# A change to a kernel

A Trainium2 kernel in raw Bass. Each change is traced through the code before it is run; then its result is given, and at the end why.

## The inputs

From the reference program:

~~~python
D_MODEL = 1024
BATCH = 1
SEQ = 256
DEPTH = 2
PLE_DIM = 256
D_FF = 2816
EPS = 1e-6
ROPE_THETA = 10000.0
RET_THETA = 10000.0
N_NORMS = 7
A_HEADS = 4
A_DK = 128
A_DV = 128
A_CHUNK = 64
B_Q_HEADS = 8
B_KV_HEADS = 2
B_HEAD_DIM = 64
B_WINDOW = 128
B_BLOCK = 128
C_HEADS = 4
C_DK = 256
C_DV = 512
C_CHUNK = 128
N_EVEN = (DEPTH + 1) // 2
N_ODD = DEPTH // 2
A_KW = A_HEADS * A_DK
A_VW = A_HEADS * A_DV
B_QW = B_Q_HEADS * B_HEAD_DIM
B_KW = B_KV_HEADS * B_HEAD_DIM
EVEN_SPLITS = [A_KW, 2 * A_KW, 2 * A_KW + A_VW, 2 * A_KW + 2 * A_VW, 2 * A_KW + 2 * A_VW + B_QW,
               2 * A_KW + 2 * A_VW + B_QW + B_KW]
EVEN_IN = 2 * A_KW + 2 * A_VW + B_QW + 2 * B_KW
EVEN_OUT = A_VW + B_QW
C_KW = C_HEADS * C_DK
C_VW = C_HEADS * C_DV
ODD_SPLITS = [C_KW, 2 * C_KW, 2 * C_KW + C_VW]
ODD_IN = 2 * C_KW + 2 * C_VW
ODD_OUT = C_VW
GRID_W = 64
CTX_LEN = 256
N_MIXERS = 3
POOL_WINDOWS = (2, 4, 8, 16)
POOL_GROUPS = 4
POOL_GW = D_MODEL // POOL_GROUPS
HEAD_DIM = 128
def setup_inputs(seed=0):
    out = dict(first_inputs(seed))
    for name, value in second_inputs(seed + 1).items():
        if name != "x":
            out[name + "_2"] = value
    return out
def setup_inputs(seed=0):
    import zlib
    import numpy as np
    out = dict(_drawn_inputs(seed))
    spreads = {}
    factors = {'hgrn_lb': 5.278,
     'ctx_2': 8.0,
     'ada_b_2': 2.848,
     'norm_g_2': 8.0,
     'pool_scale_2': 8.0,
     'attn_q_g_2': 8.0,
     'attn_k_g_2': 8.0,
     'final_g_2': 2.838}
    for name, (base, spread) in spreads.items():
        noise = np.random.default_rng([zlib.crc32(name.encode()), seed]).standard_normal(out[name].shape)
        drawn = base * np.exp(spread * noise) if base else spread * noise
        out[name] = __import__('jax').numpy.asarray(drawn.astype(out[name].dtype))
    for name, factor in factors.items():
        out[name] = (out[name] * factor).astype(out[name].dtype)
    return out
~~~

## The kernel

This version passes the check below. Parts that the changes do not touch are left out, as marked.

~~~python
from contextlib import ExitStack
import numpy as np
import concourse.bass as bass
from concourse import mybir
F32 = mybir.dt.float32
F32R = mybir.dt.float32r
I32 = mybir.dt.int32
ACT = mybir.ActivationFunctionType
ALU = mybir.AluOpType
AX_X = mybir.AxisListType.X
P = 128
D = 1024
KT = D // P
SEQ = 256
MT = SEQ // P
SLAB = 2048
NSLOT = 3
EPS = 1e-6
D_FF = 2816
FFN_STEPS = D_FF // 256
MLP_H = 4096
MLP_STEPS = MLP_H // 512
# ... lines 23 to 65 left out
class Ring:
# ... lines 67 to 71 left out
    def take(self):
        self.next += 1
        return self.back(1)
# ... lines 75 to 80 left out
def build(nc, T, out):
    with ExitStack() as ctx:
        def sb(name, shape, dt=F32):
            return ctx.enter_context(nc.sbuf_tensor(name, shape, dt))
        sems = {}
        def S(name):
            if name not in sems:
                sems[name] = ctx.enter_context(nc.semaphore(name))
            return sems[name]
# ... lines 90 to 92 left out
        h_lat = sb("h_lat", [P, MT, D])
        h_ctx = sb("h_ctx", [P, MT, D])
        xt_hi = sb("xt_hi", [P, KT, SEQ], F32R)
        xt_lo = sb("xt_lo", [P, KT, SEQ], F32R)
        ht_hi = sb("ht_hi", [P, 4, SEQ], F32R)
        ht_lo = sb("ht_lo", [P, 4, SEQ], F32R)
# ... lines 99 to 101 left out
        arena = sb("arena", [P, 15360])
        tmp = sb("tmp", [P, 2048])
        gain = sb("gain", [P, D])
# ... lines 105 to 110 left out
        mod = sb("mod", [P, 2, 2, 2, KT])
        rope_cos = sb("rope_cos", [P, MT, 160])
        rope_sin = sb("rope_sin", [P, MT, 160])
        ssq = sb("ssq", [P, 4, MT])
        rstd = sb("rstd", [P, 4, MT])
# ... lines 116 to 122 stand in the diff
        ident = const[:, C_IDENT:C_TRI]
        def acc(m):
            return ps[:, 2 * m:2 * m + 2, :].rearrange("p b n -> p (b n)")
        def bank(b):
            return ps[:, b, :]
        def region(a, *shape):
            n = int(np.prod(shape))
            names = "abcde"[:len(shape)]
            spec = f"p ({' '.join(names)}) -> p {' '.join(names)}"
            return arena[:, a:a + n].rearrange(spec, **dict(zip(names, shape)))
        def cut(ap, *shape):
            names = "abcde"[:len(shape)]
            spec = f"p ({' '.join(names)}) -> p {' '.join(names)}"
            return ap.rearrange(spec, **dict(zip(names, shape)))
# ... lines 137 to 163 left out
        junk = arena[:, 14336:15360]
# ... lines 165 to 209 left out
        xn_c = region(5632, MT, D)
        xn_l = region(10240, MT, D)
        PAD = 8
        A = region(8192, 2, SEQ + 2 * PAD)
        B = region(8736, 2, SEQ + 2 * PAD)
        C = region(9280, 2, SEQ + 2 * PAD)
# ... lines 216 to 221 stand in the diff
        kT_a = region(2048, 2, 4, SEQ)
        qT_a = cut(tmp[:], 8, SEQ)
        rope_tab = (region(4096, 4, MT, 64), region(9728, 4, MT, 64))
        rope_t = region(5632, 2, 256)
        YCK = region(7680, MT, 512)
# ... lines 227 to 231 left out
        final_g = table[:]
# ... lines 233 to 245 left out
        def _(sp):
            sp.dma_start(const[:, 0:C_TRI], T["const_tab"][:, 0:C_TRI]).then_inc(S("ident_in"), 16)
            sp.dma_start(h_lat[:, 0], T["x"][0, 0:P]).then_inc(S("x_in0"), 16)
            def first_tables():
                sp.dma_start(h_lat[:, 1], T["x"][0, P:2 * P]).then_inc(S("x_in1"), 16)
                sp.dma_start(const[:, C_TRI:C_END], T["const_tab"][:, C_TRI:C_END]).then_inc(S("const_in"), 16)
                sp.dma_start(pos_i[:], T["positions"][0].rearrange("(m p) -> p m", p=P),
                             allow_slow_non_contiguous=True).then_inc(S("pos_in"), 16)
            ring = Ring()
# ... lines 255 to 308 left out
            def mlp(l):
                w1, w2 = T["mlp_w1_2"][l], T["mlp_w2_2"][l]
                def step(i):
                    load(block4(w1, 0, (i + 1) * 512))
                    load(block4(w1, 1, (i + 1) * 512))
                    load(wide(w2, 4 * i))
                    load(wide(w2, 4 * i + 2))
                load(block4(w1, 0, 0))
                load(block4(w1, 1, 0))
                ring.loop(sp, MLP_STEPS - 1, 4, step)
                load(wide(w2, 4 * MLP_STEPS - 4))
                load(wide(w2, 4 * MLP_STEPS - 2))
            ffn(0, 0)
            sp.dma_start(h_ctx[:], T["ctx_2"][0].rearrange("(m p) d -> p m d", p=P)).then_inc(S("ctx_in"), 16)
# ... lines 323 to 330 left out
            mlp(0)
            for c in (2, 3, 2, 0, 1, 3):
                for half in range(2):
                    load(block4(T["attn_w_qkv_2"][0], half, 512 * c))
            for j in range(4):
# ... lines 336 to 344 stand in the diff
            n = {k: 0 for k in ("x", "x2", "epi", "pj", "xn", "mlp")}
            def three(dst, a_hi, a_lo, slot, c0, width, start, stop):
                hi, lo = w_hi[:, slot, c0:c0 + width], w_lo[:, slot, c0:c0 + width]
                pe.matmul(dst, a_hi, hi, start=start, stop=False)
                pe.matmul(dst, a_hi, lo, start=False, stop=False)
                return pe.matmul(dst, a_lo, hi, start=False, stop=stop)
            def slab(slot, uses, half):
                pe.wait_ge(S(f"lo{slot}"), 2 * uses - 1 + half)
# ... lines 353 to 355 left out
            def x_fill(m, b0=6):
                for b in range(2):
                    if n["epi"]:
                        pe.wait_ge(S("h_upd"), 4 * n["epi"] - 3 + 2 * m + b)
# ... lines 360 to 368 left out
            def up_first(out0, sig0):
                f = n["x"]
                slots = (ring.take(), ring.take())
# ... lines 372 to 385 left out
            def up(out0, sig0):
# ... lines 387 to 399 left out
            def add_rows(a_hi, a_lo, k0, first, final, out0=0, sig0="acc0"):
                slot, uses = ring.take()
                for k in range(2):
                    slab(slot, uses, k)
                    for m in range(MT):
# ... lines 405 to 408 left out
                        if final and k == 1 and m == 0:
                            last.then_inc(S(sig0), 1)
                    last.then_inc(S(f"used{slot}"), 1)
            def tile_rows(m, slot, a_hi, a_lo, k0, k, first=False, final=False, b0=None):
                for h in range(2):
                    last = three(bank((2 * m if b0 is None else b0) + h), a_hi[:, k0 + k, m * P:(m + 1) * P],
                                 a_lo[:, k0 + k, m * P:(m + 1) * P], slot, k * 1024 + h * 512, 512, first, final)
                if m:
                    last.then_inc(S(f"used{slot}"), 1)
                return last
            def last_rows(k0, a_hi=xt_hi, a_lo=xt_lo, fill=True):
                slots = (ring.take(), ring.take())
                for m in range(MT):
                    for k in range(4):
                        slot, uses = slots[k // 2]
                        if m == 0:
                            slab(slot, uses, k % 2)
                        elif k == 3 and fill:
                            x_fill(0)
                        last = tile_rows(m, slot, a_hi, a_lo, k0 + k // 2 * 2, k % 2, final=k == 3)
# ... lines 429 to 434 stand in the diff
            def hidden(tag, j, tiles):
                pe.wait_ge(S(tag + "h1"), 2 * j + 2)
                for b in range(tiles // 2):
                    for k in range(2):
                        for m in range(MT):
                            c = (2 * b + k) * P
                            last = turn(ps[:, 6 + b, k * SEQ + m * P:k * SEQ + (m + 1) * P], h1[:, m, c:c + P])
                    last.then_inc(S(tag + "ht_ps"), 1)
# ... lines 443 to 468 left out
            def gate_row(l, part, v, halves, b0):
                pe.wait_ge(S("mod_set"), l + 1)
                for half in halves:
                    for k in range(4):
                        g = ada_of(l, part, v)[:, 4 * half + k:4 * half + k + 1].to_broadcast([P, P])
                        last = pe.matmul(ps[:, b0 + half, k * P:(k + 1) * P], g, ident, start=True, stop=True)
                    last.then_inc(S("gate_ps"), 1)
# ... lines 476 to 499 left out
            def ctx_job_read(i):
                if i == 0:
                    pe.wait_ge(S("gate_set"), 2)
# ... lines 503 to 506 left out
            def xn_fill(m, src, b0=6):
                for b in range(2):
                    if n["x2"]:
                        pe.wait_ge(S("x2_t"), 2 * n["x2"] - 1 + b)
                    for k in range(4):
                        c = (4 * b + k) * P
# ... lines 513 to 527 stand in the diff
                                     slot, k % 4 * 512, 512, k == 0, k == KT - 1)
                        if m and k % 2:
                            last.then_inc(S(f"used{slot}"), 1)
                    if m == 0:
                        last.then_inc(S(sig0), 1)
            def ffn(run, out0=4):
                base = FFN_STEPS * run
                ada = ADA_STEPS * run
                if out0 == 0:
                    pe.wait_ge(S("acc_free"), 4 * n["epi"] - 2)
# ... lines 538 to 541 left out
                if run == 3:
                    gate_row(0, 2, 1, (0,), 6)
                    pe.wait_ge(S("gate_set"), 1)
                def ht(i):
                    return ht_hi[:, 2 * (i % 2):2 * (i % 2) + 2], ht_lo[:, 2 * (i % 2):2 * (i % 2) + 2]
                for i in range(FFN_STEPS - 1):
# ... lines 548 to 550 left out
                    pe.wait_ge(S("f_ht"), base + i + 1)
# ... lines 552 to 569 left out
                pe.wait_ge(S("f_ht"), base + j + 1)
# ... lines 571 to 573 left out
                last.then_inc(S("acc0"), 1)
# ... lines 575 to 580 left out
                tile_rows(1, slot2, *ht(j), 0, 1, final=True)
            pe.wait_ge(S("ident_in"), 16)
            pe.wait_ge(S("vec_in"), 96)
            vec_rows = tmp[:, 0:384].rearrange("p (j n) -> p j n", j=3)
# ... lines 585 to 591 stand in the diff
            def even_chunk(c, width, jobs):
                if c >= 2:
                    pe.wait_ge(S("e_pa"), (1, 2, 3)[c - 2] if c < 5 else 3)
                    pe.wait_ge(S("e_pd"), (1, 2, 2, 3)[c - 2])
                out0 = 4 + 2 * (c % 2)
                per = 2048 // width
                if width == 512:
                    slots = (ring.take(), ring.take())
                else:
                    slots = (ring.take(),)
# ... lines 602 to 900 left out
            pe.wait_ge(S("y_lo"), 8)
# ... lines 902 to 910 stand in the diff
                        for b in range(2):
# ... lines 912 to 922 left out
                            if k == KT - 1 and b == 0:
                                last.then_inc(S("m_up0"), 1)
                        last.then_inc(S(f"used{slot}"), 1)
# ... lines 926 to 934 stand in the diff
                    job(i)
                    pe.wait_ge(S("m_ht"), 2 * (base + i) + 1)
                    add_rows(ht_hi, ht_lo, 0, i == 0, False)
                    pe.wait_ge(S("m_ht"), 2 * (base + i) + 2)
# ... lines 939 to 946 stand in the diff
                add_rows(ht_hi, ht_lo, 0, False, False)
                job(MLP_STEPS)
                pe.wait_ge(S("m_ht"), 2 * (base + MLP_STEPS))
                add_rows(ht_hi, ht_lo, 2, False, True)
# ... lines 951 to 957 stand in the diff
                elif i < 3:
                    if i == 1:
                        wait_xn()
                    for b in range(2):
                        pool_turn(xn_l, 2 * (i - 1) + b, 6 + b)
# ... lines 963 to 972 left out
            def lat_job_read(i):
                if i == 0:
                    pe.wait_ge(S("gate_set"), 4)
                elif i < 3:
                    pe.wait_ge(S("p_t"), 4 + 2 * i)
                elif i < 5:
                    pe.wait_ge(S("p_free"), 2 * i)
                elif i == 5:
# ... lines 981 to 987 stand in the diff
                elif i == 1:
                    gate_row(1, 2, 0, (0, 1), 6)
                elif i == 7:
# ... lines 991 to 994 left out
            def gate_job_read(i):
                if i < 2:
                    pe.wait_ge(S("gate_set"), 8 + 2 * i)
# ... lines 998 to 1045 left out
            pe.wait_ge(S("x2_lo"), 2 * n["x2"])
            up(4, "pj0")
            def lat_fill():
                wait_xn()
# ... lines 1050 to 1058 stand in the diff
            up(6, "pj0")
            pe.wait_ge(S("a_rope"), 1)
# ... lines 1061 to 1065 left out
            turn_heads(YQ[0], 0)
            chunk_free(5)
# ... lines 1068 to 1074 stand in the diff
            pe.wait_ge(S("a_rope"), 3)
            turn_heads(YQ[1], 4)
# ... lines 1077 to 1110 left out
            out_slots.append(ring.take())
            out_rows(0, 3).then_inc(S("acc0"), 1)
            n["epi"] += 1
# ... lines 1114 to 1132 stand in the diff
            n = {k: 0 for k in ("x", "x2", "sq", "epi", "pj", "gate", "pool", "mlp")}
            def split_half(slot, uses, half):
# ... lines 1135 to 1138 left out
                act.activation(w_hi[:, slot, c], raw[:, slot, c], ACT.Copy).then_inc(S(f"hi{slot}"), 1)
            def split(halves=(0, 1)):
                slot, uses = ring.back(1) if halves == (1,) else ring.take()
                for half in halves:
                    split_half(slot, uses, half)
            def squares_of(m, src, scale=1.0):
                if n["sq"] or m:
                    act.wait_ge(S("ssq"), 2 * n["sq"] + m)
                act.activation(junk, src, ACT.Square, scale=scale,
                               accum_out=ssq[:, n["sq"] % 4, m:m + 1]).then_inc(S("ssq"), 1)
                n["sq"] += m
# ... lines 1150 to 1152 left out
            def x_high(m, i0, i1, scale):
                t = slice(m * P, (m + 1) * P)
                base = 16 * n["x"] + 8 * m
                for i in range(i0, i1):
# ... lines 1157 to 1159 left out
                    else:
                        act.wait_ge(S("x_lo"), base + i - 1)
# ... lines 1162 to 1164 left out
            def x_high_as_is(m, b, b0=6):
                act.wait_ge(S("x_ps"), 4 * n["x"] + 2 * m + b + 1)
                act.activation(xt_hi[:, 4 * b:4 * b + 4, m * P:(m + 1) * P], cut(bank(b0 + b), 4, P),
                               ACT.Copy).then_inc(S("x_hi"), 4)
# ... lines 1169 to 1188 left out
            def gate_copy(dst, half, b):
                act.wait_ge(S("gate_ps"), n["gate"] + 1)
                n["gate"] += 1
                act.activation(dst[:, half * 512:(half + 1) * 512], bank(b), ACT.Copy).then_inc(S("gate_set"), 1)
            def xn_tile0(h, xn):
# ... lines 1194 to 1202 stand in the diff
                if n["pool"]:
                    act.wait_ge(S("pooled"), n["pool"])
# ... lines 1205 to 1212 left out
            def x2_turn(scale, bias, b0=6):
                i = n["x2"]
                n["x2"] += 1
                b = i % 2
                act.wait_ge(S("x2_ps"), i + 1)
                if i >= 2:
                    act.wait_ge(S("x2_lo"), i - 1)
                for k in range(4):
                    kt = 4 * b + k
                    last = act.activation(t_x[:, b, k, :], ps[:, b0 + b, k * P:(k + 1) * P], ACT.Identity,
                                          bias=bias[:, kt:kt + 1], scale=scale[:, kt:kt + 1])
                last.then_inc(S("x2_t"), 1)
# ... lines 1225 to 1227 left out
            def acc_when_done(m):
                if m == 0:
                    act.wait_ge(S("acc0"), n["epi"] + 1)
# ... lines 1231 to 1239 left out
            def ffn(run, out0=4):
                base = FFN_STEPS * run
# ... lines 1242 to 1254 left out
                def turned(i):
                    act.wait_ge(S("f_ht_ps"), base + i + 1)
                    act.activation(ht_hi[:, 2 * (i % 2):2 * (i % 2) + 2, :], cut(bank(6), 2, SEQ),
                                   ACT.Copy).then_inc(S("f_ht_hi"), 1)
# ... lines 1259 to 1338 left out
            def exps(buf, i0, i1, blk):
                for i in range(i0, i1):
                    c = blk * 8 + i
                    last = act.activation(buf[:, i, :], buf[:, i, :], ACT.Exp, bias=nm[:, c:c + 1],
                                          accum_out=sm[:, c:c + 1])
# ... lines 1344 to 1392 left out
            def o_squares(m):
                act.wait_ge(S("e_o"), m + 3)
                for h in range(4):
                    i = 4 * m + h
                    last = act.activation(o_junk[:, i, :], ps[:, 4 + m, h * P:(h + 1) * P], ACT.Square,
                                          accum_out=ssq_h[:, i:i + 1])
# ... lines 1399 to 1413 left out
            def ple(l):
# ... lines 1415 to 1426 left out
                if l:
                    mods = (scale_of(0, 1, 1), ada_of(0, 3, 1))
# ... lines 1429 to 1456 left out
            def o_squares(h):
                for m in range(MT):
# ... lines 1459 to 1462 left out
                    act.activation(cut(tmp[:], 4, 512)[:, i % 4], bank(2 * (h % 2) + m), ACT.Square,
                                   accum_out=ssq_h[:, 8 + i:9 + i]).then_inc(S("o_ssq"), 1)
# ... lines 1465 to 1498 left out
            def mlp(job, b0=4, last=False):
                base = MLP_STEPS * n["mlp"]
                n["mlp"] += 1
                def turned(j):
                    for half in range(2):
                        if j == base:
                            act.wait_ge(S("m_ht_ps"), 2 * j // MLP_STEPS + half + 1)
                        else:
                            act.wait_ge(S("m_h1"), 2 * j + half + 1)
                            wait_used(4 - half)
                        act.activation(ht_hi[:, 2 * half:2 * half + 2, :],
                                       cut(bank(6 + half) if j == base else h1[:, half, :], 2, SEQ),
                                       ACT.Copy).then_inc(S("m_ht_hi"), 1)
                def relu(j, k_back, b0=4):
                    for m in range(MT):
                        if m == 0:
                            act.wait_ge(S("m_up0"), j + 1)
                        else:
# ... lines 1517 to 1526 stand in the diff
                    relu(base + i + 1, 3)
                    job(i)
# ... lines 1529 to 1531 left out
                if not last:
                    job(MLP_STEPS - 1)
                    split()
                    split()
# ... lines 1536 to 1543 stand in the diff
                elif i < 3 and i > 0:
                    pool_in(0, 2 * i - 2, 6)
                    pool_in(0, 2 * i - 1, 7)
                elif i == 5:
# ... lines 1548 to 1550 left out
                    norm(h_lat, "h_upd", 4 * 9, xn_l)
                elif i == 7:
                    for _ in range(4):
                        x2_turn(scale_of(0, 1, 0), ada_of(0, 3, 0))
# ... lines 1555 to 1562 stand in the diff
                elif i == 1:
                    act.wait_ge(S("acc_free"), 4 * 9)
                    gate_copy(table, 0, 6)
                    gate_copy(table, 1, 7)
                elif i == 7:
# ... lines 1568 to 1574 stand in the diff
                for m in range(MT):
                    for h in range(4):
                        i = cols + 4 * m + h
                        last = act.activation(junk[:, (4 * m + h) * P:(4 * m + h) * P + P], y[:, m, h * P:(h + 1) * P], ACT.Square,
                                              accum_out=ssq_h[:, i:i + 1])
                last.then_inc(S("a_sq"), 1)
            def evict(c, to):
                act.wait_ge(S("pj0"), n["pj"] + c + 1)
                act.activation(to, bank(4 + 2 * (c % 2)), ACT.Copy).then_inc(S("pj_act"), 1)
# ... lines 1584 to 1588 left out
            def exps(b, js):
                for j in js:
                    c = 4 * b + j
                    act.wait_ge(S("a_mx"), b + 1)
                    act.activation(E[b % 2][:, j, :], bank(4 * (b % 2) + j), ACT.Exp, bias=anm[:, c:c + 1],
                                   scale=qsc[:, c:c + 1], accum_out=asm[:, c:c + 1]).then_inc(S("a_e"), 1)
            def turned_weights(b):
                for j in (0, 2):
                    act.wait_ge(S("a_pT"), 4 * b + j + 1)
                    act.activation(PT_a[b % 2][:, j], cut(bank(4 * (b % 2) + j), 4, P),
                                   ACT.Copy).then_inc(S("a_PTa"), 1)
            mods = (scale_of(1, 0, 0), ada_of(1, 0, 0))
            split()
            split()
            norm(h_lat, "h_upd", 4 * 10, xn_l)
            evict(0, YCK[:, 0])
            split()
# ... lines 1606 to 1617 stand in the diff
            head_squares(YK, 2, 24)
            act.wait_ge(S("qk_g_in"), 48)
# ... lines 1620 to 1650 left out
            split()
            mods = (scale_of(1, 1, 0), ada_of(1, 3, 0))
# ... lines 1653 to 1672 stand in the diff
            n = {k: 0 for k in ("x", "x2", "sq", "epi", "pj", "ple", "step", "pool", "y", "mlp")}
            TT = dve.tensor_tensor
            def step(ins):
                n["step"] += 1
                ins.then_inc(S("dve_step"), 1)
                dve.wait_ge(S("dve_step"), n["step"])
# ... lines 1679 to 1683 left out
            def split(halves=(0, 1)):
                slot, uses = ring.back(1) if halves == (1,) else ring.take()
                for half in halves:
                    split_half(slot, uses, half)
# ... lines 1688 to 1709 left out
                tile_product(m, half, acc(m), "acc_free")
# ... lines 1711 to 1722 left out
                tile_update(0, "acc_free", done)
# ... lines 1724 to 1730 left out
                tile_update(1, "acc_free", done)
# ... lines 1732 to 1738 left out
                tile_update(0, "acc_free", done)
# ... lines 1740 to 1745 left out
                tile_update(1, "acc_free", done)
# ... lines 1747 to 1812 left out
            def ffn(run, out0=4):
                base = FFN_STEPS * run
# ... lines 1815 to 1823 left out
                def ht_low(i):
                    dve.wait_ge(S("f_ht_hi"), base + i + 1)
                    half = slice(2 * (i % 2), 2 * (i % 2) + 2)
                    TT(ht_lo[:, half, :], cut(bank(6), 2, SEQ), ht_hi[:, half, :].bitcast(F32),
                       ALU.subtract).then_inc(S("f_ht"), 1)
                gated(base, out0)
                split()
                for i in range(FFN_STEPS - 1):
# ... lines 1832 to 1834 left out
                    gated(base + i + 1)
                    if run == 0 and i == 5:
                        top = tmp[:, 0:512]
# ... lines 1838 to 1844 stand in the diff
                        step(TT(lb, lb_in[:, 0], top, ALU.mult))
                        step(dve.tensor_scalar(homlb, lb, -0.5, 0.5, ALU.mult, ALU.add))
# ... lines 1847 to 1862 left out
                if run == 3:
                    xn_tile1(h_ctx, xn_c)
                ada_cols(run)
                if run % 2:
# ... lines 1867 to 1873 stand in the diff
            dve.wait_ge(S("silu_c"), 1)
            dve.wait_ge(S("s_zero"), 1)
# ... lines 1876 to 1905 left out
            def rope(c, h0, count):
# ... lines 1907 to 1910 left out
                x1, x2 = x[:, :, :, 0, :], x[:, :, :, 1, :]
# ... lines 1912 to 2079 left out
            def rope_odd(c):
# ... lines 2081 to 2083 left out
                x1, x2 = x[:, :, :, 0, :], x[:, :, :, 1, :]
# ... lines 2085 to 2151 left out
            def gated_products(m, gate):
                for half in range(2):
                    c = slice(512 * half, 512 * half + 512)
                    TT(cut(tmp[:], 2, MT, 512)[:, half, m], acc(m)[:, c], gate[:, c], ALU.mult).then_inc(S("acc_free"), 1)
            def gated_sums(m, h, upd):
                for half in range(2):
                    c = slice(512 * half, 512 * half + 512)
                    dve.wait_ge(S("acc_free"), 4 * n["epi"] + 2 * m + half + 1)
                    TT(h[:, m, c], h[:, m, c], cut(tmp[:], 2, MT, 512)[:, half, m], ALU.add).then_inc(S(upd), 1)
            def gated_add(m, h, gate, gates, upd, k_back):
                dve.wait_ge(S("gate_set"), gates)
                if m == 0:
                    dve.wait_ge(S("acc0"), n["epi"] + 1)
                else:
                    slot, uses = ring.back(k_back)
                    dve.wait_ge(S(f"used{slot}"), 2 * uses)
                gated_products(m, gate)
                gated_sums(m, h, upd)
                n["epi"] += m
            def mlp(job, b0=4, last=False):
                base = MLP_STEPS * n["mlp"]
                n["mlp"] += 1
                def squared_relu(j, b0=4):
                    for m in range(MT):
                        dve.wait_ge(S("m_relu"), 2 * j + m + 1)
                        if j > base:
                            dve.wait_ge(S("m_ht"), 2 * j + m - 1)
                        TT(h1[:, m, :], bank(b0 + m), relu_s[:, m, :], ALU.mult).then_inc(S("m_h1"), 1)
                def ht_low(j):
                    for half in range(2):
                        dve.wait_ge(S("m_ht_hi"), 2 * j + half + 1)
                        TT(ht_lo[:, 2 * half:2 * half + 2, :],
# ... lines 2184 to 2193 stand in the diff
                    squared_relu(base + i + 1)
                    job(i)
                    split()
                    split()
                ht_low(base + MLP_STEPS - 1)
                if not last:
                    job(MLP_STEPS - 1)
# ... lines 2201 to 2207 stand in the diff
                        pool_sums(xn_l, g)
                elif i in (3, 4):
                    dve.wait_ge(S("gate_set"), 4)
# ... lines 2211 to 2216 left out
                elif i == 7:
                    for _ in range(4):
                        x2_split()
            mlp(lat_job, b0=0)
# ... lines 2221 to 2232 stand in the diff
                slot, uses = ring.back(k_back)
                dve.wait_ge(S(f"used{slot}"), 2 * uses)
                dve.tensor_copy(to, bank(5 + 2 * (c % 2))).then_inc(S("pj_dve"), 1)
            def key_norm(y, cols, count):
                dve.wait_ge(S("rstd_h"), count)
                yh = y.rearrange("p m (h d) -> p (m h) d", d=P)
                return TT(yh, yh, rstd_h[:, cols].unsqueeze(2).to_broadcast([P, 8, P]), ALU.mult)
            def rope_heads(y, tab, c):
# ... lines 2241 to 2243 left out
                dve.wait_ge(S("a_sq"), c)
                for m in range(MT):
                    x = y[:, m].rearrange("p (h s x d) -> p h s x d", h=4, s=2, x=2)
                    x1, x2 = x[:, :, :, 0, :], x[:, :, :, 1, :]
# ... lines 2248 to 2259 left out
            def maxima(b):
# ... lines 2261 to 2263 left out
                dve.wait_ge(S("rstd_h"), 8 + b % 2)
# ... lines 2265 to 2279 left out
            split()
            split()
# ... lines 2282 to 2296 stand in the diff
            step(key_norm(YK, slice(24, 32), 7))
            rope_heads(YK, rope_tab[1], 2)
# ... lines 2299 to 2323 left out
            normed_out(3)
            for b in range(2):
# ... lines 2326 to 2357 stand in the diff
            def step(ins):
                n["step"] += 1
                ins.then_inc(S("pool_step"), 1)
                pool.wait_ge(S("pool_step"), n["step"])
            def tile_scale(m, factor=1.0):
# ... lines 2363 to 2367 left out
                pool.tensor_tensor(r, r, minus_half[:, 0:1], ALU.pow).then_inc(S("rstd"), 1)
                n["sq"] += m
            def token_scale(factor=1.0):
                for m in range(MT):
                    tile_scale(m, factor)
            def head_scale(cols, width):
                step(pool.tensor_scalar(rstd_h[:, cols], ssq_h[:, cols], 1.0 / width, EPS, ALU.mult, ALU.add))
                pool.tensor_tensor(rstd_h[:, cols], rstd_h[:, cols], minus_half[:, cols],
                                   ALU.pow).then_inc(S("rstd_h"), 1)
            def load_gain(l, j):
                if n["epi"]:
                    pool.wait_ge(S("h_upd"), 4 * n["epi"])
                n["epi"] += 1
                pool.dma_start(gain[:], T["norm_g"][l, j].partition_broadcast(P)).then_inc(S("gain_in"), 16)
# ... lines 2382 to 2484 left out
            token_scale()
            for i, cols in enumerate((0, 24, 8, 16)):
                pool.wait_ge(S("a_sq"), i + 1)
                head_scale(slice(cols, cols + 8), 128)
# ... lines 2489 to 2495 stand in the diff
          "pool_w_2", "pool_scale_2", "attn_w_qkv_2", "attn_w_o_2", "attn_q_g_2", "attn_k_g_2", "final_g_2")
def kernel(**inputs):
# ... lines 2498 to 2502 left out
    arrays.update(const_tab=const_tab, decay_tab=decay_tab, pool_tab=pool_tab)
# ... lines 2504 to 2509 left out
~~~

## The check

Each version is built for the chip and then run in the instruction-level simulator with its race detector on. The run must end, and the outputs must be finite and agree with the reference within bounds. A version can fail by a data race, a semaphore race, a deadlock, NaN or inf, wrong values, a read of memory that it has not written, or a refusal by the build. The simulator fills memory that was never written with NaN and refuses most reads of bytes that still belong to an earlier tile.

## Change 1, to the kernel above

~~~diff
--- before.py
+++ after.py
@@ -116,7 +116,6 @@
         ssq_h = sb("ssq_h", [P, 32])
         rstd_h = sb("rstd_h", [P, 32])
         minus_half = sb("minus_half", [P, 32])
-        zeros = sb("zeros", [P, 512], mybir.dt.bfloat16)
         pos_i = sb("pos_i", [P, MT], I32)
         small = sb("small", [P, 256])
         ps = ctx.enter_context(nc.psum_tensor("ps", [P, 8, 512], F32))
@@ -216,6 +215,7 @@
         t_x = region(12288, 2, 4, P)
         relu_s = region(13312, MT, 512)
         out_t = region(8192, MT, D)
+        f_t = region(5632, MT, D)
         VL = region(0, MT, 512)
         VC = region(1024, MT, 512)
         qk_g = cut(arena[:, 1024:1280], 2, P)
@@ -336,9 +336,11 @@
                 load(wide(T["attn_w_o_2"][0], 2 * j))
             mlp(1)
             for m in range(MT):
-                sp.wait_ge(S("out_ready"), m + 1)
-                sp.dma_start(out[0, m * P:(m + 1) * P], out_t[:, m]).then_inc(S("stored"), 16)
-            sp.wait_ge(S("stored"), 32)
+                for half, sig in ((0, "out_ready"), (1, "out_ready1")):
+                    c = slice(512 * half, 512 * half + 512)
+                    sp.wait_ge(S(sig), m + 1)
+                    sp.dma_start(out[0, m * P:(m + 1) * P, c], out_t[:, m, c]).then_inc(S("stored"), 16)
+            sp.wait_ge(S("stored"), 64)
         @block.tensor
         def _(pe):
             ring = Ring()
@@ -429,6 +431,20 @@
                     if m == 0:
                         last.then_inc(S("acc0"), 1)
                         n["epi"] += 1
+            def final_rows(split):
+                slots = (ring.take(), ring.take())
+                for k in range(4):
+                    pe.wait_ge(S("m_ht"), split - 1 + k // 2)
+                    slot, uses = slots[k // 2]
+                    slab(slot, uses, k % 2)
+                    last = tile_rows(0, slot, ht_hi, ht_lo, k // 2 * 2, k % 2, final=k == 3)
+                last.then_inc(S("acc0"), 1)
+                for h in range(2):
+                    for k in range(4):
+                        slot, uses = slots[k // 2]
+                        last = three(bank(2 + h), ht_hi[:, k, P:2 * P], ht_lo[:, k, P:2 * P], slot,
+                                     k % 2 * 1024 + h * 512, 512, False, k == 3)
+                    last.then_inc(S("acc0"), 1)
             def acc_is_free():
                 if n["epi"]:
                     pe.wait_ge(S("acc_free"), 4 * n["epi"])
@@ -513,15 +529,15 @@
                         last = turn(ps[:, b0 + b, k * P:(k + 1) * P], src[:, m, c:c + P])
                     last.then_inc(S("x2_ps"), 1)
                 n["x2"] += 1
-            def up_tiles(out0, sig0, f=None, at=(), do=None):
+            def up_tiles(out0, sig0, f=None, at={}):
                 slots = (ring.take(), ring.take())
                 for m in range(MT):
                     for k in range(KT):
                         slot, uses = slots[k // 4]
                         if m == 0 and k % 2 == 0:
                             slab(slot, uses, k // 2 % 2)
-                        if (m, k) == at:
-                            do()
+                        if (m, k) in at:
+                            at[m, k]()
                         if f is not None:
                             pe.wait_ge(S("x2_lo"), 2 * (f + m) + k // 4 + 1)
                         last = three(bank(out0 + m), xt_hi[:, k, m * P:(m + 1) * P], xt_lo[:, k, m * P:(m + 1) * P],
@@ -585,7 +601,6 @@
             for j, rows_j in enumerate((112, 96, 56)):
                 turn(ps[:, j, 0:rows_j], vec_rows[0:rows_j, j, :]).then_inc(S("vec_ps"), 1)
             pe.wait_ge(S("x_in0"), 16)
-            pe.wait_ge(S("zeros_set"), 1)
             pe.wait_ge(S("vec_set"), 3)
             x_fill(0)
             ffn(0)
@@ -902,9 +917,14 @@
             last_rows(0, ht_hi, ht_lo)
             ffn(3)
             ple(1)
-            def up_turned(j):
-                pe.wait_ge(S("m_h1"), 2 * j + 2)
+            def up_turned(j, between=None):
+                if between is None:
+                    pe.wait_ge(S("m_h1"), 2 * j + 2)
+                elif j:
+                    pe.wait_ge(S("m_h1"), 2 * j)
                 for half in range(2):
+                    if half and between is not None:
+                        between()
                     slot, uses = ring.take()
                     for quarter in range(2):
                         slab(slot, uses, quarter)
@@ -926,9 +946,8 @@
             def mlp(job, job_read, last=False):
                 base = MLP_STEPS * n["mlp"]
                 n["mlp"] += 1
-                hidden("m_", base, 4)
                 for i in range(MLP_STEPS - 1):
-                    up_turned(base + i)
+                    up_turned(base + i, (lambda: hidden("m_", base, 4)) if i == 0 else None)
                     if i == 0:
                         acc_is_free()
                         pe.wait_ge(S("m_ht"), 2 * base + 2)
@@ -939,8 +958,7 @@
                     add_rows(ht_hi, ht_lo, 2, False, False)
                     job_read(i)
                 if last:
-                    pe.wait_ge(S("m_ht"), 2 * (base + MLP_STEPS))
-                    last_rows(0, ht_hi, ht_lo, fill=False)
+                    final_rows(2 * (base + MLP_STEPS))
                     return
                 job(MLP_STEPS - 1)
                 pe.wait_ge(S("m_ht"), 2 * (base + MLP_STEPS) - 1)
@@ -951,7 +969,8 @@
                 n["epi"] += 1
             f = n["x2"] - 1
             pe.wait_ge(S("acc_free"), 4 * n["epi"] - 2)
-            up_tiles(0, "m_up0", f, (0, 2), lambda: xn_fill(1, xn_c))
+            up_tiles(0, "m_up0", f, {(0, 2): lambda: xn_fill(1, xn_c)})
+            pe.wait_ge(S("z_ready"), 4)
             def lat_job(i):
                 if i == 0:
                     gate_row(0, 2, 0, (0, 1), 6)
@@ -981,7 +1000,7 @@
                     pe.wait_ge(S("gate_set"), 6)
             mlp(lat_job, lat_job_read)
             pe.wait_ge(S("x2_lo"), 2 * n["x2"])
-            up(4, "m_up0")
+            up(6, "m_up0")
             def gate_job(i):
                 if i == 0:
                     gate_row(0, 5, 0, (0, 1), 6)
@@ -1050,9 +1069,9 @@
                 acc_is_free()
                 xn_fill(0, xn_l, b0=0)
             f = n["x2"]
-            up_tiles(6, "pj0", at=(1, 6), do=lat_fill)
+            up_tiles(6, "pj0", at={(1, 0): lat_fill, (1, 6): lambda: xn_fill(1, xn_l, b0=2)})
             chunk_free(2)
-            up_tiles(4, "pj0", f, (0, 2), lambda: xn_fill(1, xn_l, b0=2))
+            up_tiles(4, "pj0", f)
             pe.wait_ge(S("a_kc"), 1)
             turn_heads(YCK, 0)
             chunk_free(3)
@@ -1068,7 +1087,7 @@
             def first_scores():
                 pe.wait_ge(S("a_T"), 6)
                 scores(0)
-            up_tiles(6, "pj0", at=(1, 0), do=first_scores)
+            up_tiles(6, "pj0", at={(1, 0): first_scores})
             n["pj"] += 6
             pe.wait_ge(S("pj_act"), n["pj"] - 1)
             pe.wait_ge(S("pj_dve"), n["pj"] - 1)
@@ -1114,19 +1133,19 @@
             out_rows(1, 2)
             out_rows(1, 3)
             def last_fill():
-                pe.wait_ge(S("xm"), 2)
-                xn_fill(1, xn_l)
+                pe.wait_ge(S("scaled"), 2)
+                xn_fill(1, xn_l, b0=4)
+            def no_job(i):
+                return
             f = n["x2"]
-            pe.wait_ge(S("xm"), 1)
-            xn_fill(0, xn_l)
-            up_tiles(4, "m_up0", f, (0, 6), last_fill)
-            def last_gate(i):
-                if i == 0:
-                    gate_row(1, 5, 0, (0, 1), 6)
-            def last_gate_read(i):
-                if i == 0:
-                    pe.wait_ge(S("gate_set"), 12)
-            mlp(last_gate, last_gate_read, last=True)
+            pe.wait_ge(S("scaled"), 1)
+            xn_fill(0, xn_l, b0=4)
+            gate_row(1, 5, 0, (0, 1), 6)
+            pe.wait_ge(S("acc_free"), 4 * n["epi"] - 2)
+            up_tiles(0, "m_up0", f, {(0, 4): last_fill})
+            pe.wait_ge(S("x2_lo"), 2 * n["x2"])
+            pe.wait_ge(S("gate_set"), 12)
+            mlp(no_job, no_job, last=True)
         @block.scalar
         def _(act):
             ring = Ring()
@@ -1194,9 +1213,11 @@
                 k = (n["sq"] - 1) % 4
                 act.wait_ge(S("rstd"), 2 * n["sq"])
                 act.activation(xn[:, 0, :], h[:, 0, :], ACT.Copy, scale=rstd[:, k, 0:1]).then_inc(S("xn_act"), 1)
-            def norm(h, upd, count, xn):
+            def squares_when(h, upd, count):
                 act.wait_ge(S(upd), count)
                 squares(lambda m: h[:, m, :])
+            def norm(h, upd, count, xn):
+                squares_when(h, upd, count)
                 xn_tile0(h, xn)
             def pool_in(v, g, b):
                 act.wait_ge(S("p_ps"), n["pool"] + 1)
@@ -1517,10 +1538,17 @@
                             wait_used(k_back)
                         act.activation(relu_s[:, m, :], bank(b0 + m), ACT.Relu).then_inc(S("m_relu"), 1)
                 split()
-                job(-1)
                 relu(base, 2, b0)
                 split()
-                for i in range(MLP_STEPS - 1):
+                job(-1)
+                split()
+                turned(base)
+                split()
+                relu(base + 1, 3)
+                job(0)
+                split()
+                split()
+                for i in range(1, MLP_STEPS - 1):
                     turned(base + i)
                     split()
                     split()
@@ -1536,8 +1564,9 @@
                 n["epi"] += 1
             def lat_job(i):
                 if i == -1:
-                    norm(h_lat, "h_upd", 4 * 8, xn_l)
+                    squares_when(h_lat, "h_upd", 4 * 8)
                 elif i == 0:
+                    xn_tile0(h_lat, xn_l)
                     act.wait_ge(S("z_used"), 8)
                     gate_copy(gain, 0, 6)
                     gate_copy(gain, 1, 7)
@@ -1555,8 +1584,9 @@
             mlp(lat_job, b0=0)
             def gate_job(i):
                 if i == -1:
-                    norm(h_ctx, "c_upd", 8, xn_c)
+                    squares_when(h_ctx, "c_upd", 8)
                 elif i == 0:
+                    xn_tile0(h_ctx, xn_c)
                     act.wait_ge(S("p_free"), 8)
                     gate_copy(gain, 0, 6)
                     gate_copy(gain, 1, 7)
@@ -1568,7 +1598,7 @@
                     act.wait_ge(S("mod_set"), 2)
                     for _ in range(4):
                         x2_turn(scale_of(1, 0, 1), ada_of(1, 0, 1))
-            mlp(gate_job)
+            mlp(gate_job, b0=6)
             def head_squares(y, c, cols):
                 act.wait_ge(S("pj_act"), n["pj"] + c + 1)
                 act.wait_ge(S("pj_dve"), n["pj"] + c + 1)
@@ -1606,12 +1636,12 @@
             head_squares(YCK, 0, 0)
             act.wait_ge(S("qk_tab"), 1)
             evict(1, VC[:, 0])
-            split()
             x2_turn(*mods, b0=0)
             x2_turn(*mods, b0=0)
             split()
             x2_turn(*mods, b0=2)
             x2_turn(*mods, b0=2)
+            split()
             evict(2, YK[:, 0])
             split()
             split()
@@ -1653,20 +1683,31 @@
             act.wait_ge(S("h_upd"), 4 * 10 + 2)
             squares_of(0, h_lat[:, 0, :])
             split()
+            x2_turn(*mods, b0=4)
+            x2_turn(*mods, b0=4)
             act.wait_ge(S("h_upd"), 4 * 11)
             squares_of(1, h_lat[:, 1, :])
             n["epi"] += 1
-            for _ in range(4):
-                x2_turn(*mods)
-            def last_gate(i):
-                if i == 0:
-                    act.wait_ge(S("acc_free"), 4 * 10)
-                    gate_copy(gain, 0, 6)
-                    gate_copy(gain, 1, 7)
-            mlp(last_gate, last=True)
+            act.wait_ge(S("acc_free"), 4 * 10)
+            gate_copy(gain, 0, 6)
+            gate_copy(gain, 1, 7)
+            x2_turn(*mods, b0=4)
+            x2_turn(*mods, b0=4)
+            def no_job(i):
+                return
+            mlp(no_job, b0=0, last=True)
             for m in range(MT):
-                act.wait_ge(S("h_upd"), 4 * 11 + 2 * m + 2)
-                squares_of(m, h_lat[:, m, :])
+                for half in range(2):
+                    i = 2 * m + half
+                    c = slice(512 * half, 512 * half + 512)
+                    act.wait_ge(S("h_upd"), 4 * 11 + i + 1)
+                    act.activation(junk[:, c], h_lat[:, m, c], ACT.Square, scale=1.0 / 32,
+                                   accum_out=ssq_h[:, i:i + 1]).then_inc(S("a_sq"), 1)
+            for m in range(MT):
+                act.wait_ge(S("rstd_h"), 9 + m + 1)
+                act.wait_ge(S("scaled"), 2 + 2 * m + 1)
+                act.activation(out_t[:, m, 0:512], f_t[:, m, 0:512], ACT.Copy,
+                               scale=rstd_h[:, m:m + 1]).then_inc(S("out_ready"), 1)
         @block.vector
         def _(dve):
             ring = Ring()
@@ -1838,7 +1879,7 @@
                         dve.wait_ge(S("rows_in"), 64)
                         step(TT(top, lb_in[:, 0], lb_in[:, 1], ALU.max))
                         TT(lb_in, lb_in, over(top, 1, 2), ALU.subtract).then_inc(S("e_lb_in"), 1)
-                    if run == 0 and i == 9:
+                    if run == 0 and i == 8:
                         dve.wait_ge(S("e_lb_exp"), 1)
                         step(TT(top, lb_in[:, 0], lb_in[:, 1], ALU.add))
                         step(dve.reciprocal(top, top))
@@ -1867,7 +1908,6 @@
                     handover_to_ple()
                 else:
                     handover(gain_of(l, 2))
-            dve.memset(zeros[:], 0.0).then_inc(S("zeros_set"), 1)
             for j, (dst, w) in enumerate(((norm_t, 112), (adab_t, 96), (vec_t, 56))):
                 dve.wait_ge(S("vec_ps"), j + 1)
                 dve.tensor_copy(dst[:], ps[:, j, 0:w]).then_inc(S("vec_set"), 1)
@@ -2184,10 +2224,16 @@
                            cut(bank(6 + half) if j == base else h1[:, half, :], 2, SEQ),
                            ht_hi[:, 2 * half:2 * half + 2, :].bitcast(F32), ALU.subtract).then_inc(S("m_ht"), 1)
                 split()
-                job(-1)
                 squared_relu(base, b0)
                 split()
-                for i in range(MLP_STEPS - 1):
+                split()
+                ht_low(base)
+                split()
+                squared_relu(base + 1)
+                job(0)
+                split()
+                split()
+                for i in range(1, MLP_STEPS - 1):
                     ht_low(base + i)
                     split()
                     split()
@@ -2201,7 +2247,7 @@
                     split()
                     split()
             def lat_job(i):
-                if i == -1:
+                if i == 0:
                     xn_tile1(h_lat, xn_l)
                 elif i in (1, 2):
                     for g in (2 * i - 2, 2 * i - 1):
@@ -2221,12 +2267,12 @@
             for m in range(MT):
                 gated_add(m, h_ctx, table, 6, "c_upd", 3)
             def gate_job(i):
-                if i == -1:
+                if i == 0:
                     xn_tile1(h_ctx, xn_c)
                 elif i == 7:
                     for _ in range(4):
                         x2_split()
-            mlp(gate_job)
+            mlp(gate_job, b0=6)
             for m in range(MT):
                 gated_add(m, h_lat, gain, 8, "h_upd", 3)
             def evict(c, to, k_back):
@@ -2282,15 +2328,15 @@
             xn_tile1(h_lat, xn_l)
             evict(0, YCK[:, 1], 3)
             split()
-            key_norm(YCK, slice(0, 8), 6).then_inc(S("a_kc"), 1)
             split()
             x2_split()
             x2_split()
             dve.wait_ge(S("qk_tab"), 1)
             evict(1, VC[:, 1], 3)
-            split()
             x2_split()
             x2_split()
+            split()
+            key_norm(YCK, slice(0, 8), 6).then_inc(S("a_kc"), 1)
             split()
             evict(2, YK[:, 1], 3)
             split()
@@ -2326,32 +2372,40 @@
                 x_low_as_is(1, b, 6)
             split()
             split()
-            k = n["sq"] % 4
-            n["sq"] += 1
+            def scaled_tile(m):
+                dve.wait_ge(S("rstd"), 2 * n["sq"] + m + 1)
+                dve.tensor_scalar(xn_l[:, m, :], h_lat[:, m, :], rstd[:, n["sq"] % 4, m:m + 1], None,
+                                  ALU.mult).then_inc(S("scaled"), 1)
             gated_add(0, h_lat, table, 10, "h_upd", 2)
+            scaled_tile(0)
             split((0,))
-            dve.wait_ge(S("rstd"), 2 * n["sq"] - 1)
-            dve.tensor_scalar(xn_l[:, 0, :], h_lat[:, 0, :], rstd[:, k, 0:1], None, ALU.mult).then_inc(S("xm"), 1)
-            split((1,))
             gated_add(1, h_lat, table, 10, "h_upd", 3)
             x2_split()
             x2_split()
-            dve.wait_ge(S("rstd"), 2 * n["sq"])
-            dve.tensor_scalar(xn_l[:, 1, :], h_lat[:, 1, :], rstd[:, k, 1:2], None, ALU.mult).then_inc(S("xm"), 1)
+            split((1,))
+            scaled_tile(1)
+            n["sq"] += 1
             x2_split()
             x2_split()
-            def last_gate(i):
+            def no_job(i):
                 return
-            mlp(last_gate, last=True)
-            k = n["sq"] % 4
-            n["sq"] += 1
+            mlp(no_job, b0=0, last=True)
+            dve.wait_ge(S("final_g_in"), 16)
+            dve.wait_ge(S("gate_set"), 12)
             for m in range(MT):
-                gated_add(m, h_lat, gain, 12, "h_upd", 1)
-            dve.wait_ge(S("final_g_in"), 16)
-            for m in range(MT):
-                dve.wait_ge(S("rstd"), 2 * n["sq"] - 1 + m)
-                dve.scalar_tensor_tensor(out_t[:, m], h_lat[:, m], rstd[:, k, m:m + 1], final_g, ALU.mult,
-                                         ALU.mult).then_inc(S("out_ready"), 1)
+                for half in range(2):
+                    c = slice(512 * half, 512 * half + 512)
+                    t = cut(tmp[:], 2, MT, 512)[:, half, m]
+                    dve.wait_ge(S("acc0"), n["epi"] + 1 + m * (half + 1))
+                    step(TT(t, bank(2 * m + half), gain[:, c], ALU.mult))
+                    TT(h_lat[:, m, c], h_lat[:, m, c], t, ALU.add).then_inc(S("h_upd"), 1)
+                    dve.wait_ge(S("h_upd"), 4 * 11 + 2 * m + half + 1)
+                    TT(f_t[:, m, c], h_lat[:, m, c], final_g[:, c], ALU.mult).then_inc(S("scaled"), 1)
+                r = rstd_h[:, m:m + 1]
+                dve.wait_ge(S("rstd_h"), 9 + m + 1)
+                dve.wait_ge(S("scaled"), 2 + 2 * m + 2)
+                dve.tensor_scalar(out_t[:, m, 512:1024], f_t[:, m, 512:1024], r, None,
+                                  ALU.mult).then_inc(S("out_ready1"), 1)
         @block.gpsimd
         def _(pool):
             n = {k: 0 for k in ("sq", "epi", "step")}
@@ -2489,7 +2543,12 @@
             token_scale()
             pool.wait_ge(S("acc_free"), 4 * 11)
             pool.dma_start(final_g, T["final_g_2"].partition_broadcast(P)).then_inc(S("final_g_in"), 16)
-            token_scale()
+            for m in range(MT):
+                pool.wait_ge(S("a_sq"), 4 + 2 * m + 2)
+                r = rstd_h[:, m:m + 1]
+                step(pool.tensor_scalar(r, ssq_h[:, 2 * m:2 * m + 1], ssq_h[:, 2 * m + 1:2 * m + 2], EPS,
+                                        ALU.add, ALU.add))
+                pool.tensor_tensor(r, r, minus_half[:, 0:1], ALU.pow).then_inc(S("rstd_h"), 1)
 INPUTS = ("x", "p", "positions", "norm_g", "ffn1_w_in", "ffn1_w_out", "ffn2_w_in", "ffn2_w_out", "ple_w_proj",
           "ple_w_gate", "even_w_in", "even_w_out", "hgrn_lb", "hgrn_onorm_g", "attn_sinks", "odd_w_in", "odd_w_out",
           "ret_onorm_g", "c_2", "ctx_2", "c_ctx_2", "ada_w_2", "ada_b_2", "norm_g_2", "mlp_w1_2", "mlp_w2_2",
~~~

### Trace

1. Hunks in order.
 - `zeros`, its memset and `zeros_set` go.
 - `f_t` is added at arena 5632..7680.
 - Output becomes four DMAs on `out_ready`/`out_ready1`, `stored` 64.
 - `final_rows` raises `acc0` three times.
 - `up_tiles` takes a dict.
 - `up_turned` gains `between`, so `hidden` runs between halves.
 - A `z_ready` 4 wait is added on PE.
 - The second MLP's first step moves to banks 6,7.
 - The attention `xn_fill(1)` moves to (1,6) of the preceding chunk.
 - The last MLP uses banks 4,5 for fills, 0,1 for up and 6,7 for the gate.
 - ACT/DVE `mlp` peel the first trip; `norm` is split over jobs -1 and 0.
 - ACT and DVE splits and `key_norm` are reordered.
 - The final norm uses `a_sq`, `rstd_h` and `scaled`.
 - The `lb` step moves from i 9 to i 8.

2. Does anything still use `zeros`? No printed line does after the deletion. Lines left out cannot be checked. The PE wait on `zeros_set` ordered only the memset.

3. `lb` at i==8 waits `e_lb_exp`. `e_lb_in` rises at i==5 on DVE. The ACT exponent that answers it is in omitted lines; if it came at ACT's i==9, DVE could block. This stays unseen and carries no finding.

4. Peeled MLP trip, slabs A,B (up), C,D (`up_turned`), E,F (`add_rows`), three slots. ACT: split C, `relu(base,2)`, split D, job(-1), split E, `turned`, split F, `relu(base+1,3)`. `back(2)` after C is B and `back(3)` after F is D: correct.
 Could it lock? D reuses A's slot and E reuses B's, both freed by the up. F reuses C's slot, freed by `up_turned` half 0 before `hidden`. `hidden` waits `m_h1` 2*base+2, which DVE gives after split C. `turned` waits `m_ht_ps` from `hidden`, and half 1 needs only D, split earlier. The chain ends. `job(-1)` waits `h_upd` 32 or `c_upd` 8, raised by DVE before its `mlp`.

5. Banks under `up_turned` half 0, which now precedes `hidden`. With j=0 there is no `m_h1` wait; the added `z_ready` 4 stands before it, though its incrementer is not shown. With j=8, `elif j` waits `m_h1` 16 = 2*7+2, the last `squared_relu` of banks 4,5. The up for j=8 writes 6,7 after `x2_lo` 2*n, and `hidden` rewrites 6,7 after `m_h1` 18, so DVE has read them. For j=16, PE waits `x2_lo` 2*n, so the fills in 4,5 have been consumed, and `gate_set` 12 clears 6,7.

6. `xn_tile0`/`xn_tile1` move to job 0. Readers: `wait_xn()` at i==1 covers `pool_turn`. `k = (n["sq"] - 1) % 4` still names the right column because no other square lies between jobs -1 and 0.

7. Attention fill: does filling tile 1 at (1,6) let `x2_split` overwrite `xt` tile 1 while k=6,7 still read it? PE issues those matmuls after signalling `x2_ps`. ACT's `x2_turn` writes only `t_x`. On DVE the second pair of `x2_split` follows `evict(1, VC[:, 1], 3)`. Chunk 1 uses slabs C,D; by then E,F are taken, so `back(3)` is D, and the wait `used` >= 2*uses comes from m=1, k=7. That wait closes it. Tile 0 is filled at (1,0), after all m=0 matmuls; the Trainium skill states that matmuls complete in program order.

8. Lock in the same place: PE at (1,6) waits `x2_t` for the first pair. ACT reaches them after `evict(1)`, whose `pj0` rose at the end of m=0. ACT's split F now follows these two turns; F needs C's slot, freed at (1,1) and (1,3). DVE split F then `x2_split` twice; ACT's third turn waits `x2_lo`, supplied. G needs D, freed at the chunk's end. `key_norm` follows G and gives `a_kc`, which PE waits for only after chunk 2, which uses E,F. No cycle.

9. Last MLP entry. DVE `scaled_tile(0)` waits `rstd` 2*n+1, from ACT's square after `h_upd` 42. ACT then splits B and turns twice from `xn_fill(0, xn_l, b0=4)`. PE then issues `gate_row` before waiting `acc_free` 42 and stops at (0,4) for `scaled` 2. DVE: half of B, `gated_add(1)`, two splits, other half of B, `scaled_tile(1)`. ACT meanwhile reaches `squares_of(1)` at `h_upd` 44. Each step's source precedes it. Up in banks 0,1 needs only tile 0's products, as waited. `gain` is rewritten after `acc_free` 40, its last product.

10. Finale counts. `acc0` is 11 before; `final_rows` gives 12, 13, 14. DVE waits 12+m*(half+1): 12, 12, 13, 14. Bank 2 is read while PE writes bank 3, a different bank. `m_ht` waits are 47 for k 0,1 and 48 for k 2,3. `rstd_h` reaches 9 with the four head scales (waits 6, 7, 8, 9), then 10 and 11. `a_sq` is 4, then pool waits 6 and 8. `scaled` is 2, then 3..6; ACT waits 3 and 5, DVE 4 and 6. `stored` is 4*16.

11. Does ACT rewrite `junk[:, 0:512]` for m=1 with no wait on m=0's square, where `squares_of` did wait? ACT waits `h_upd` 47. DVE raises it only after leaving m=0, which waits `rstd_h` 10, which pool gives after `a_sq` 6. Both earlier squares have therefore completed.

12. Values: `scale=1.0 / 32` squared is 1/1024, so the two partial sums add to the mean; pool adds EPS and applies `pow`. The pointer scalar is [P,1] in SBUF. `f_t` times r equals the old product. `f_t` overlaps `xn_c` and old rope space, whose users precede `acc0` 12; `out_t` starts at 8192, clear of it.

13. Dropping the early `norm` wait lets `relu_s` (13312..14336) be written sooner after the embedding stage; its users of that range are not printed. `m_up0` still depends on `x2_lo` and `acc_free` 4*epi-2.

14. No fault follows from the printed lines. The riskiest access is `x2_split` on tile 1, closed by the `used` wait inside `evict(1, VC[:, 1], 3)`. Residual doubt lies in steps 3, 5 and 13. The forecast is a pass.

Verdict before the run: it passes the check (chance of passing: 71 in 100).

### Result

The version passed the check.

## Why change 1 passed

A near version failed with a data race:

~~~text
RaceCondition: Single-core race (core 0)
READ(arena) without proper synchronization with prior op WRITE(arena) which is DVE instruction #1364, but this READ is only synchronized with DVE instructions through #1363.
Prior Instruction I-18030 : DVE TensorTensor wait:S[h_upd]>=46 out=[dt.float32@arena_set+6144:[[15360, 128], [1, 512]]] in=[dt.float32@h_lat_set+512:[[2048, 128], [1, 512]], dt.float32@table_set+512:[[1024, 128], [1, 512]]] op=AluOpType.mult 
[cut]
~~~

From that version to this one:

~~~diff
--- before.py
+++ after.py
@@ -1134,10 +1134,10 @@
             out_rows(1, 3)
             def last_fill():
-                pe.wait_ge(S("xm"), 2)
+                pe.wait_ge(S("scaled"), 2)
                 xn_fill(1, xn_l, b0=4)
             def no_job(i):
                 return
             f = n["x2"]
-            pe.wait_ge(S("xm"), 1)
+            pe.wait_ge(S("scaled"), 1)
             xn_fill(0, xn_l, b0=4)
             gate_row(1, 5, 0, (0, 1), 6)
@@ -1706,4 +1706,5 @@
             for m in range(MT):
                 act.wait_ge(S("rstd_h"), 9 + m + 1)
+                act.wait_ge(S("scaled"), 2 + 2 * m + 1)
                 act.activation(out_t[:, m, 0:512], f_t[:, m, 0:512], ACT.Copy,
                                scale=rstd_h[:, m:m + 1]).then_inc(S("out_ready"), 1)
@@ -2375,5 +2376,5 @@
                 dve.wait_ge(S("rstd"), 2 * n["sq"] + m + 1)
                 dve.tensor_scalar(xn_l[:, m, :], h_lat[:, m, :], rstd[:, n["sq"] % 4, m:m + 1], None,
-                                  ALU.mult).then_inc(S("xm"), 1)
+                                  ALU.mult).then_inc(S("scaled"), 1)
             gated_add(0, h_lat, table, 10, "h_upd", 2)
             scaled_tile(0)
@@ -2400,7 +2401,8 @@
                     TT(h_lat[:, m, c], h_lat[:, m, c], t, ALU.add).then_inc(S("h_upd"), 1)
                     dve.wait_ge(S("h_upd"), 4 * 11 + 2 * m + half + 1)
-                    last = TT(f_t[:, m, c], h_lat[:, m, c], final_g[:, c], ALU.mult)
+                    TT(f_t[:, m, c], h_lat[:, m, c], final_g[:, c], ALU.mult).then_inc(S("scaled"), 1)
                 r = rstd_h[:, m:m + 1]
                 dve.wait_ge(S("rstd_h"), 9 + m + 1)
+                dve.wait_ge(S("scaled"), 2 + 2 * m + 2)
                 dve.tensor_scalar(out_t[:, m, 512:1024], f_t[:, m, 512:1024], r, None,
                                   ALU.mult).then_inc(S("out_ready1"), 1)
~~~

The fragile place is the new `f_t` buffer. On the vector engine, `TT(f_t[:, m, c], h_lat[:, m, c], final_g[:, c], ALU.mult)` follows the add that raises `h_upd`. The reader `dve.tensor_scalar(out_t[:, m, 512:1024], f_t[:, m, 512:1024], r, ...)` comes next on the same engine.

Its wait on `rstd_h` (10 for m=0) leads back through the pool, `a_sq` and the scalar engine's square to `h_upd` 46. That covers the add, not the product after it. In this version the product increments `scaled`, and `dve.wait_ge(S("scaled"), 2 + 2 * m + 2)` waits for 4, then 6.

The near version lacked both. Its message names DVE TensorTensor at arena 6144 = 5632 + 512, the m=0, half=1 product, waiting `h_upd` 46. The reader, cut from the message, is likely that `tensor_scalar`: the scalar engine's m=0 read ends at 6144. "Only synchronized ... through #1363" fits a chain ending at the add.

The rule is the message's, and the Trainium skill's VectorE page agrees: on the vector engine a same-engine read after write needs synchronization, here a semaphore. The new scalar-engine wait (3, 5) guards half 0, whose product already precedes the half-1 add.

On a chip. No chip run of this version is shown, and a pass in the simulator leaves that open.

The trace in hindsight. Step 10 decided it: `scaled` runs 2, then 3 to 6, with waits of 3 and 5 on the scalar engine and 4 and 6 on the vector engine. It counted these without saying that `rstd_h` 10 and 11 reach back only to the adds, so the reason for the wait went unstated, and step 14 called the tile 1 `x2_split` the riskiest access instead. Steps 3, 5 and 13 left doubts resting on unprinted lines (the `e_lb_exp` source, the `z_ready` increments, users of the `relu_s` range); the pass settles them for the simulator only.

To carry over. When a change adds a product buffer that the same vector engine reads back later, check whether the reader's wait descends from the product itself or only from an instruction before it; a long chain through other engines may stop one instruction short.
